# A change to a kernel

A Trainium2 kernel in Tile for eight cores. Each change is traced through the code before it is run; then its result is given, and at the end why.

## The inputs

From the reference program:

~~~python
D_MODEL = 1024
BATCH = 1
SEQ = 1024
DEPTH = 1
PLE_DIM = 256
GRID_W = 64
H_DIFF = 4
DH_DIFF = 64
DV_DIFF = 2 * DH_DIFF
H_NA = 8
DH_NA = 64
WIN_R = 8
WIN_C = 16
N_BUCKETS = 32
MAX_DIST = 128
Q_BLOCK = 128
W_A = H_DIFF * DV_DIFF
W_B = H_NA * DH_NA
D_MIX = W_A + W_B
SPLITS = (
    2 * H_DIFF * DH_DIFF,
    2 * H_DIFF * DH_DIFF,
    W_A,
    W_A,
    W_B,
    W_B,
    W_B,
    W_B,
)
D_IN = sum(SPLITS)
EPS = 1e-6
NEG = -1e30
kernel_name = "hybrid_diffattn_natten_encoder_layer"
_first_inputs = setup_float32
_narrow_inputs = setup_float32
~~~

The reference program's inputs, by name, type and shape, before any split over the cores:

~~~text
x: bfloat16 [1, 1024, 1024]
p: bfloat16 [1, 1, 1024, 256]
norm_g: bfloat16 [1, 1024]
w_in: bfloat16 [1, 1024, 4096]
w_out: bfloat16 [1, 1024, 1024]
q_norm_a: bfloat16 [1, 64]
k_norm_a: bfloat16 [1, 64]
lam_q1: bfloat16 [1, 64]
lam_k1: bfloat16 [1, 64]
lam_q2: bfloat16 [1, 64]
lam_k2: bfloat16 [1, 64]
subln_g: bfloat16 [1, 128]
t5_bias: bfloat16 [32, 4]
q_norm_b: bfloat16 [1, 64]
k_norm_b: bfloat16 [1, 64]
na_rpb: bfloat16 [1, 8, 15, 31]
w_ple_gate: bfloat16 [1, 1024, 1024]
w_ple_proj: bfloat16 [1, 256, 1024]
~~~

## The kernel

This version passes the check below. Parts that the changes do not touch are left out, as marked.

~~~python
import ml_dtypes
import numpy as np
import concourse.bass as bass
import concourse.tile as tile
from concourse import mybir
from concourse.libnrt import PhysicalAddress, get_dma_mask_from_physical, logical_to_physical_core_id
from contextlib import ExitStack
F32 = mybir.dt.float32
BF16 = mybir.dt.bfloat16
F16 = mybir.dt.float16
ACT = mybir.ActivationFunctionType
ALU = mybir.AluOpType
GROUPS = [list(range(8))]
# ... lines 14 to 24 left out
        "p": (None, None, ("core_a", "core_b", "hbm"), None),
        "t5_bias": (None, ("core_a", "core_b")),
        "na_rpb": (None, ("core_a", "core_b", "hbm"), None, None),
    }
def _onehot():
    m = np.zeros((32, 2048), np.float32)
    rel = np.arange(2048) - 1024
    rel[0] = -1023
    bucket = np.zeros(2048, np.int64)
    for start, b in BUCKET_STARTS:
        bucket[rel >= start] = b
    m[bucket, np.arange(2048)] = 1.0
    return m
def _na_masks():
    col = np.zeros((128, 2, 40), np.float32)
    row = np.zeros((128, 12), np.float32)
    for ri in range(4):
        for ci in range(32):
            q = ri * 32 + ci
            for half, base in ((0, max(ci - 8, 0)), (1, min(ci, 24))):
                for cj in range(40):
                    if not base <= cj < base + 16:
                        col[q, half, cj] = NEG
            for j in range(12):
                if not 0 <= j - ri < 8:
                    row[q, j] = NEG
    return np.concatenate([col.reshape(128, 80), row], axis=1)
def kernel(tc, ins, outs):
    nc = tc.nc
    out = outs[0]
    x = ins["x"][0]
    w_in = ins["w_in"][0]
    w_out = ins["w_out"][0]
    w_gate = ins["w_ple_gate"][0]
    w_proj = ins["w_ple_proj"][0]
    p_in = ins["p"][0, 0]
    onehot_d = nc.inline_tensor(_onehot().astype(ml_dtypes.bfloat16), name="onehot")
    blk = np.kron(np.eye(2), np.ones((64, 64))).astype(np.float32)
    cst_d = nc.inline_tensor(np.concatenate([np.eye(128), blk, _na_masks()], axis=1).astype(ml_dtypes.bfloat16), name="cst_d")
    pid = nc.partition_id()
    head = pid // 2
    half = pid % 2
    LW = 1984
    l_dram = nc.dram_tensor("l_line", (128, LW), BF16)
    rpb_dram = nc.dram_tensor("rpb_line", (32, 560), BF16)
    with ExitStack() as es:
        cst = es.enter_context(tc.sbuf_pool(name="cst", bufs=1))
        wk = es.enter_context(tc.sbuf_pool(name="wk", bufs=2))
        ps = es.enter_context(tc.psum_pool(name="ps", bufs=2))
        nc.scalar.preload_act_table_set("natural_log_exp_and_others")
        def bank(shape, dt=F32, name="b"):
            return ps.tile(shape, dt, tag="b", bufs=4, name=name)
        def pair(shape, dt=F32, name="a"):
            return ps.tile(shape, dt, tag="a", bufs=2, name=name)
        wv = w_in.rearrange("(c p) n -> p c n", p=128)
        xr = cst.tile([128, 1024], BF16, name="xr")
        nc.sync.dma_start(out=xr[:], in_=x[:, :])
        grow = cst.tile([128, 1024], BF16, name="grow")
        nc.scalar.dma_start(out=grow[:], in_=ins["norm_g"][0:1, :].to_broadcast([128, 1024]))
        consts = cst.tile([128, 348], BF16, name="consts")
        nc.scalar.dma_start(out=consts[:], in_=cst_d[:, :])
        zrow = cst.tile([32, 64], BF16, name="zrow")
        nc.gpsimd.memset(zrow[:], 0.0)
        nc.gpsimd.dma_start(out=rpb_dram[:, 0:32], in_=zrow[:, 0:32])
        nc.gpsimd.dma_start(out=rpb_dram[:, 497:560], in_=zrow[:, 0:63])
        nc.gpsimd.dma_start(out=rpb_dram[:, 32:497], in_=ins["na_rpb"][0].rearrange("h a b -> h (a b)").to_broadcast([32, 465]))
        po = cst.tile([128, 256], BF16, name="po")
        nc.sync.dma_start(out=po[:], in_=p_in[:, :])
        wos = cst.tile([128, 1024], BF16, name="wos")
        wB = cst.tile([128, 8, 256], BF16, name="wB")
        wA = cst.tile([128, 8, 512], BF16, name="wA")
# ... lines 96 to 104 stand in the diff
        nc.gpsimd.dma_start(out=t5_t[:], in_=ins["t5_bias"][:, :])
        gvec = cst.tile([128, 4], BF16, name="gvec")
        for t, nm, lo in ((2, "q_norm_b", 0), (2, "k_norm_b", 64), (1, "k_norm_a", 0), (1, "k_norm_a", 64),
                          (0, "q_norm_a", 0), (0, "q_norm_a", 64)):
            nc.gpsimd.dma_start(out=gvec[lo:lo + 64, t:t + 1], in_=ins[nm][0].rearrange("(p o) -> p o", o=1))
        t4 = cst.tile([128, 12, 48], BF16, name="t4")
        for ri in range(4):
# ... lines 112 to 126 stand in the diff
        eps_t = cst.tile([128, 1], F32, name="eps_t")
        nc.vector.memset(eps_t[:], EPS)
        epss_t = cst.tile([128, 1], F32, name="epss_t")
        nc.vector.memset(epss_t[:], EPS * 2.0 ** -80)
        sh_t = cst.tile([128, 1], F32, name="sh_t")
        nc.vector.memset(sh_t[:], float(-40 * np.log(2.0)))
        one_t = cst.tile([128, 1], F32, name="one_t")
        nc.vector.memset(one_t[:], 1.0)
        zero_t = cst.tile([128, 1], F32, name="zero_t")
        nc.vector.memset(zero_t[:], 0.0)
        ones_b = cst.tile([128, 640], BF16, name="ones_b")
        nc.vector.memset(ones_b[:], 1.0)
        qb = cst.tile([128, 1024], F16, name="qb")
        kb = cst.tile([128, 1024], F16, name="kb")
        ka = cst.tile([128, 1024], F16, name="ka")
        q1 = cst.tile([128, 512], F16, name="q1")
        q2 = cst.tile([128, 512], F16, name="q2")
        nc.vector.memset(qb[64:128, :], 0.0)
        nc.vector.memset(kb[64:128, :], 0.0)
        nc.vector.memset(q1[64:128, :], 0.0)
        nc.vector.memset(q2[0:64, :], 0.0)
        prn = [[cst.tile([128, 360 if t in (0, 3) else 480], BF16, name="prn%d%d" % (t, c)) for c in range(2)] for t in range(4)]
        for c in range(2):
            nc.gpsimd.memset(prn[0][c][:, 320:360], 0.0)
# ... lines 151 to 157 stand in the diff
        xTa, xTb = xTab[:, 0], xTab[:, 1]
        rstd = cst.tile([128, 1], F32, name="rstd")
        sqx = wk.tile([128, 1024], BF16, tag="prd0", name="sqx")
        nc.scalar.activation(sqx[:], xr[:], ACT.Square, bias=zero_t[:], accum_out=rstd[:])
        xg = wk.tile([128, 1024], F32, tag="nsd", name="xg")
        nc.vector.tensor_tensor(xg[:], xr[:], grow[:], ALU.mult)
        nc.scalar.activation(rstd[:], rstd[:], ACT.Ln, bias=eps_t[:], scale=1.0 / 1024)
        nc.scalar.activation(rstd[:], rstd[:], ACT.Exp, bias=zero_t[:], scale=-0.5)
        xs = [cst.tile([128, 512], F16, name="xs%d" % h) for h in range(2)]
        xn = [cst.tile([128, 4, 128], F16, name="xn%d" % h) for h in range(2)]
        nc.vector.tensor_scalar(xs[0][:], xg[:, 0:512], rstd[:, 0:1], None, ALU.mult)
        nc.scalar.activation(xs[1][:], xg[:, 512:1024], ACT.Copy, scale=rstd[:, 0:1])
        for h in range(2):
            pt = bank([128, 4, 128], F16, name="pt")
            for c in range(4):
                nc.tensor.transpose(pt[:, c, :], xs[h][:, 128 * c:128 * (c + 1)], identh[:])
            if h:
                nc.scalar.copy(xn[h][:], pt[:])
            else:
                nc.vector.tensor_copy(xn[h][:], pt[:])
        with tc.collective(replica_groups=GROUPS, shared_outs=[xTa, xTb], sems=2) as cc:
            ia = cc.remote_dma_broadcast_einops(xTa.rearrange("p r c t -> p r (c t)"), xn[0][:].rearrange("p c t -> p (c t)"), remote_sem=cc.sems[0], repeat="R p f -> S p R f")
# ... lines 180 to 185 stand in the diff
        for j in range(4):
            lps = bank([128, 512], name="lps")
            nc.tensor.matmul(lps[:], lhsT=t5_b[:], rhs=onehot_b[:, 512 * j:512 * (j + 1)], start=True, stop=True)
            if j % 2:
                nc.scalar.copy(lrow[:, 512 * j:512 * (j + 1)], lps[:])
            else:
                nc.vector.tensor_copy(lrow[:, 512 * j:512 * (j + 1)], lps[:])
        woT = cst.tile([128, 8, 128], BF16, name="woT")
        xrT = cst.tile([128, 8, 128], BF16, name="xrT")
        pT = cst.tile([128, 2, 128], BF16, name="pT")
        def transposed(dst, src, n):
            tp = bank([128, n, 128], BF16, name="tp")
            for c in range(n):
                nc.tensor.transpose(tp[:, c, :], src[:, 128 * c:128 * (c + 1)], ident)
# ... lines 200 to 214 stand in the diff
        nc.sync.dma_start(out=wp[:], in_=w_proj.rearrange("(c p) n -> p c n", p=128))
        wo = cst.tile([128, 8, 1024], BF16, name="wo")
        nc.sync.dma_start(out=wo[:], in_=w_out.rearrange("(c p) n -> p c n", p=128))
        bias_na = cst.tile([128, 2, 2, 12, 40], BF16, name="bias_na")
        for c in range(2):
            o = 8 if c == 0 else 0
            nc.vector.tensor_tensor(bias_na[:, c, 0], t4[:, :, o:o + 40],
                                    masks[:, 40 * c:40 * c + 40].unsqueeze(1).to_broadcast([128, 12, 40]), ALU.add)
            nc.vector.tensor_tensor(bias_na[:, c, 1], bias_na[:, c, 0],
                                    masks[:, 80:92].unsqueeze(2).to_broadcast([128, 12, 40]), ALU.add)
        gs = cst.tile([128, 4], F32, name="gs")
        nc.vector.tensor_scalar(gs[:, 0:1], gvec[:, 0:1], 0.125, None, ALU.mult)
        nc.vector.tensor_copy(gs[:, 1:2], gvec[:, 1:2])
        nc.vector.tensor_scalar(gs[0:64, 2:3], gvec[0:64, 2:3], 0.125, None, ALU.mult)
# ... lines 229 to 235 stand in the diff
            t, cc_ = xTc(c)
            return t[:, 4 * sh:4 * sh + 4, cc_, :]
        def xown(c):
            t, cc_ = xTc(c)
            return t[:, :, cc_, bass.ds(half * 64, 64)]
        def acc(pp, w, col, rhs_of, cs):
            for c in cs:
                nc.tensor.matmul(pp, lhsT=w[:, c, col:col + 128], rhs=rhs_of(c), start=(c == 0), stop=(c == 7))
        vz = cst.tile([128, 1024], BF16, name="vz")
        zbs = cst.tile([64, 1024], BF16, name="zbs")
        va = cst.tile([128, 8, 128], BF16, name="va")
        zas = cst.tile([128, 512], F32, name="zas")
        vbn = cst.tile([128, 8, 2, 64], BF16, name="vbn")
        vst = cst.tile([64, 8, 2, 120], BF16, name="vst")
        vg = vz[0:64].rearrange("d (r c) -> d r c", c=64)
        CH = (0, 3, 6, 9, 4, 7, 10, 13)
        pq = [bank([128, 512], name="pq") for _ in range(2)]
        pv_ = [bank([128, 512], name="pv_") for _ in range(2)]
        HI, LO = range(0, 4), range(4, 8)
        for sh in range(2):
            acc(pq[sh][:], wB, 0, lambda c: xhalf(c, sh), HI)
        for sh in range(2):
            acc(pv_[sh][:], wB, 128, lambda c: xhalf(c, sh), HI)
        spb = pair([128, 2, 512], name="spb")
        sqs = [wk.tile([128, 512], BF16, tag="sqn", name="sqn") for _ in range(2)]
        for sh in range(2):
            acc(pq[sh][:], wB, 0, lambda c: xhalf(c, sh), LO)
            nc.scalar.activation(sqs[sh][:], pq[sh][:], ACT.Square, bias=zero_t[:])
        for sh in range(2):
            acc(pv_[sh][:], wB, 128, lambda c: xhalf(c, sh), LO)
            nc.tensor.matmul(spb[:, sh, :], lhsT=blk_b, rhs=sqs[sh][:], start=True, stop=True)
        nc.vector.tensor_copy(vz[:, 0:512], pv_[0][:])
        def rsqrt(src, scale=1.0 / 64):
            rs = wk.tile([128, 512], F32, tag="rsn", name="rsn")
            nc.scalar.activation(rs[:], src, ACT.Ln, bias=eps_t[:], scale=scale)
            nc.scalar.activation(rs[:], rs[:], ACT.Exp, bias=zero_t[:], scale=-0.5)
            return rs
        def scaled(dst, pp, gv, rs, lo, hi, f=lambda a: a):
            nc.vector.scalar_tensor_tensor(dst, f(pp[lo:hi]), gv[lo:hi], f(rs[lo:hi]), ALU.mult, ALU.mult)
        for sh in range(2):
            rs = rsqrt(spb[:, sh, :])
            for c in range(2):
                dst = qb[0:64].rearrange("d (t c r w) -> d t c r w", t=4, c=2, r=4)[:, 2 * sh:2 * sh + 2, c]
                scaled(dst, pq[sh], gqb8, rs, 0, 64, lambda a: a.rearrange("d (t r c w) -> d t r c w", t=2, c=2, r=4)[:, :, :, c])
            scaled(kb[0:64, 512 * sh:512 * (sh + 1)], pq[sh], gqb8, rs, 64, 128)
        nc.scalar.copy(vz[:, 512:1024], pv_[1][:])
        for k, r in enumerate(CH):
            for c in range(2):
                nc.gpsimd.tensor_copy(vst[:, k, c].rearrange("d (r c) -> d r c", c=40), vg[:, r:r + 3, 24 * c:24 * c + 40])
        yb = cst.tile([64, 1024], BF16, name="yb")
        kg = kb[:].rearrange("d (r c) -> d r c", c=64)
        ROWS = ((0, 8, 4, 0, (0, 1, 2), 0), (0, 11, 0, 1, (0, 1, 2, 3), 0),
                (4, 15, 0, 1, (4, 5, 6, 7), 0), (8, 16, 0, 0, (5, 6, 7), 40))
        N = [{} for _ in range(4)]
        def na_scores(t):
            lo, hi, jr, kind, chunks, lead = ROWS[t]
            nk = (hi - lo) * 40
            sp = pair([128, 2, 512], name="sna")
            N[t]["sp"] = sp
            for c in range(2):
                nc.tensor.matmul(sp[:, c, 0:nk].rearrange("q (r c) -> q r c", c=40),
                                 lhsT=qb[:, 256 * t + 128 * c:256 * t + 128 * c + 128],
                                 rhs=kg[:, lo:hi, 24 * c:24 * c + 40], start=True, stop=True)
        def na_soft(t):
            lo, hi, jr, kind, chunks, lead = ROWS[t]
            nr = hi - lo
            nk = nr * 40
            l = wk.tile([128, 2], F32, tag="lna", name="lna")
            for c in range(2):
                ns = wk.tile([128, 440], F32, tag="nsna", name="nsna")
                mx = wk.tile([128, 1], F32, tag="mxna", name="mxna")
                nc.vector.tensor_tensor_reduce(out=ns[:, 0:nk], in0=N[t]["sp"][:, c, 0:nk],
                                               in1=bias_na[:, c, kind, jr:jr + nr, :].rearrange("q r c -> q (r c)"),
                                               scale=-1.0, scalar=3e38, op0=ALU.add, op1=ALU.min, accum_out=mx[:])
                nc.scalar.activation(prn[t][c][:, lead:lead + nk], ns[:, 0:nk], ACT.Exp, bias=mx[:], scale=-1.0, accum_out=l[:, c:c + 1])
            N[t]["l"] = l
        def na_diag(t):
            rl = wk.tile([128, 2], F32, tag="rlna", name="rlna")
            nc.vector.reciprocal(rl[:], N[t]["l"][:])
            dg = wk.tile([128, 2, 128], BF16, tag="dgna", name="dgna")
            for c in range(2):
                nc.vector.tensor_scalar(dg[:, c, :], ident, rl[:, c:c + 1], None, ALU.mult)
            N[t]["dg"] = dg
        def na_flip(t):
            nch = len(ROWS[t][4])
            pts = wk.tile([128, 2, 4, 128], BF16, tag="ptsna", name="ptsna")
            for c in range(2):
                ptp = bank([128, 4, 128], name="ptna")
                for j in range(nch):
                    nc.tensor.matmul(ptp[0:120, j, :], lhsT=prn[t][c][:, 120 * j:120 * j + 120], rhs=N[t]["dg"][:, c, :], start=True, stop=True)
                if c:
                    nc.scalar.copy(pts[0:120, c, 0:nch, :], ptp[0:120, 0:nch, :])
                else:
                    nc.vector.tensor_copy(pts[0:120, c, 0:nch, :], ptp[0:120, 0:nch, :])
            N[t]["pts"] = pts
        def na_av(t):
            chunks = ROWS[t][4]
            op = bank([64, 2, 128], name="ona")
            for c in range(2):
                for j, k in enumerate(chunks):
                    nc.tensor.matmul(op[:, c, :], lhsT=vbn[0:120, k, c, :], rhs=N[t]["pts"][0:120, c, j, :], start=(j == 0), stop=(j == len(chunks) - 1))
            for c in range(2):
                yv = yb[:].rearrange("d (r c) -> d r c", c=64)[:, 4 * t:4 * t + 4, 32 * c:32 * c + 32]
                zv = zbs[:].rearrange("d (r c) -> d r c", c=64)[:, 4 * t:4 * t + 4, 32 * c:32 * c + 32]
                nc.vector.tensor_tensor(yv, op[:, c].rearrange("d (r c) -> d r c", c=32), zv, ALU.mult)
        def b_values(g):
            pvt = bank([128, 4, 2, 64], BF16, name="pvt")
            for j in range(4):
                for c in range(2):
                    nc.tensor.transpose(pvt[0:120, j, c, :], vst[:, 4 * g + j, c], ident[0:64, 0:64])
            nc.vector.tensor_copy(vbn[0:120, 4 * g:4 * g + 4], pvt[0:120])
        def silu(dst, src, lo, hi, n, dt):
            zc = wk.tile([128, n], dt, tag="zc", name="zc")
            nc.vector.tensor_scalar(zc[lo:hi], src, -60.0, None, ALU.max)
            e = wk.tile([128, n], F32, tag="nsd", name="se")
            nc.scalar.activation(e[lo:hi], zc[lo:hi], ACT.Exp, bias=zero_t[lo:hi], scale=-1.0)
# ... lines 352 to 452 stand in the diff
            d["pr"].append(pr)
        def d_diag(i):
            d = D[i]
            rl = wk.tile([128, 2], F32, tag="rld", name="rld")
            nc.vector.reciprocal(rl[:], d["l"][:])
            d["dg"] = []
            for m in range(2):
                dg = wk.tile([128, 128], BF16, tag="dgd%d" % m, name="dgd")
                if m:
                    nc.vector.tensor_scalar(dg[:], ident, rl[:, m:m + 1], neglam[:, 0:1], ALU.mult, ALU.mult)
                else:
                    nc.vector.tensor_scalar(dg[:], ident, rl[:, m:m + 1], None, ALU.mult)
                d["dg"].append(dg)
# ... lines 466 to 496 stand in the diff
        wogs = cst.tile([128, 1024], BF16, name="wogs")
        wog = cst.tile([128, 8, 1024], BF16, tag="xT", name="wog")
        SL = (slice(0, 512), slice(512, 1024))
        def side_wog(n):
            pw = bank([128, 512], name="pw")
            for c in range(8):
                nc.tensor.matmul(pw[:], lhsT=woT[:, c, :], rhs=wg[:, c, SL[n]], start=(c == 0), stop=(c == 7))
            if n:
# ... lines 505 to 535 stand in the diff
            for c in range(8):
                nc.tensor.matmul(pg[:, n, :], lhsT=xrT[:, c, :], rhs=wg[:, c, SL[n]], start=(c == 0), stop=False)
        for n in range(2):
            nc.tensor.matmul(pout[:, n, :], lhsT=ident, rhs=xr[:, SL[n]], start=True, stop=False)
            for h in range(4):
                nc.tensor.matmul(pout[:, n, :], lhsT=rbc[:, h, :], rhs=wo[:, 4 + h, SL[n]], start=False, stop=False)
            for h in range(4):
                nc.tensor.matmul(pg[:, n, :], lhsT=rbc[:, h, :], rhs=wog[:, 4 + h, SL[n]], start=False, stop=False)
        ra = cst.tile([128, 8, 64], BF16, name="ra")
        with tc.collective(replica_groups=GROUPS, shared_outs=[ra[:]], sems=1) as cc:
            i1 = cc.remote_dma_broadcast_einops(ra[:], ya[:].rearrange("p (s f) -> p s f", s=8), remote_sem=cc.sems[0], rearrange="R p S f -> S p R f")
            cc.wait_inc(cc.sems[0], i1, acquire=[ra[:]])
        every_t = cst.tile([128, 2, 8, 512], BF16, tag="wg", name="every")
        every = [every_t[:, n] for n in range(2)]
        ots = [cst.tile([128, 512], BF16, name="ot%d" % n) for n in range(2)]
        for n in range(2):
            for h in range(4):
                nc.tensor.matmul(pg[:, n, :], lhsT=ra[:, 2 * h:2 * h + 2, :], rhs=wog[:, h, SL[n]], start=False, stop=(h == 3))
            for h in range(4):
                nc.tensor.matmul(pout[:, n, :], lhsT=ra[:, 2 * h:2 * h + 2, :], rhs=wo[:, h, SL[n]], start=False, stop=(h == 3))
            e = wk.tile([128, 512], F32, tag="rsn", name="e")
            nc.scalar.activation(e[:], pg[:, n, :], ACT.Sigmoid, bias=zero_t[:])
            nc.vector.tensor_tensor(e[:], e[:], pj[n][:], ALU.mult)
            nc.vector.tensor_tensor(ots[n][:], e[:], pout[:, n, :], ALU.add)
        ov = out[0].rearrange("(r p) f -> p r f", r=8)
        with tc.collective(replica_groups=GROUPS, shared_outs=[every[0], every[1]], sems=2) as cc:
            for arm in tc.SwitchCoreId([mybir.EngineType.Pool, mybir.EngineType.SP], n=128):
                rank = arm.logical % 8
                src = arm.pa.phys
                dst = logical_to_physical_core_id(arm.logical - rank)
                pa = PhysicalAddress.from_phys(dst)
                mask = get_dma_mask_from_physical(src, dst)
                for n in range(2):
                    cc.remote_dma(every[n][:, rank, :], ots[n][:], remote_sem=cc.sems[n], pid=pa.pnc, routing_id=pa.rid, dma_engine_mask=mask)
                if rank == 0:
                    total = sum(bin(get_dma_mask_from_physical(logical_to_physical_core_id(arm.logical + r), src)).count("1") for r in range(8))
                    for n in range(2):
                        cc.wait_inc(cc.sems[n], total, acquire=[every[n]])
                    for n in range(2):
                        nc.sync.dma_start(out=ov[:, :, SL[n]], in_=every[n])
~~~

## The check

Each version is built for the chip and then run in the instruction-level simulator with its race detector on. The run must end, and the outputs must be finite and agree with the reference within bounds. A version can fail by a data race, a semaphore race, a deadlock, NaN or inf, wrong values, a read of memory that it has not written, or a refusal by the build. The simulator fills memory that was never written with NaN and refuses most reads of bytes that still belong to an earlier tile. Tile gives a tile its slot at its first write; tiles of one tag take their slots in the order in which the code first writes them, while other ready work may be reordered; a deadlock over slots is found when the kernel is built.

## Change 1, to the kernel above

~~~diff
--- before.py
+++ after.py
@@ -96,9 +96,6 @@
         for dst, src in ((0, 2048), (64, 2560), (128, 3072), (192, 3584)):
             nc.sync.dma_start(out=wB[:, :, dst:dst + 64], in_=wv[:, :, bass.ds(pid * 64 + src, 64)])
         KA, VA, QA, ZA = 0, 128, 256, 384
-        def load_wA(dst, src):
-            nc.sync.dma_start(out=wA[:, :, dst:dst + 128], in_=wv[:, :, bass.ds(head * 128 + src, 128)])
-        nc.sync.dma_start(out=wos[:], in_=w_out[bass.ds(pid * 128, 128), :])
         onehot_b = cst.tile([32, 2048], BF16, name="onehot_b")
         nc.gpsimd.dma_start(out=onehot_b[:], in_=onehot_d[:, :])
         t5_t = cst.tile([32, 1], BF16, name="t5_t")
@@ -112,15 +109,6 @@
             off = 32 + (3 - ri) * 31 + 15 - 8
             rb = rpb_dram[0:1, off:off + 1]
             nc.sync.dma_start(out=t4[32 * ri:32 * ri + 32], in_=bass.AP(rb.tensor, rb.offset, [[559, 32], [31, 12], [1, 48]]))
-        load_wA(KA, 512)
-        load_wA(VA, 1024)
-        load_wA(QA, 0)
-        load_wA(ZA, 1536)
-        gsub = cst.tile([128, 1], BF16, name="gsub")
-        nc.sync.dma_start(out=gsub[:], in_=ins["subln_g"][0].rearrange("(p o) -> p o", o=1))
-        lam_in = cst.tile([128, 4, 64], BF16, name="lam_in")
-        for j, nm in enumerate(("lam_q1", "lam_k1", "lam_q2", "lam_k2")):
-            nc.sync.dma_start(out=lam_in[:, j, :], in_=ins[nm][0:1, :].to_broadcast([128, 64]))
         ident = consts[:, 0:128]
         blk_b = consts[:, 128:256]
         masks = consts[:, 256:348]
@@ -151,7 +139,7 @@
             nc.gpsimd.memset(prn[1][c][:, 440:480], 0.0)
             nc.gpsimd.memset(prn[2][c][:, 440:480], 0.0)
             nc.gpsimd.memset(prn[3][c][:, 0:40], 0.0)
-        es.enter_context(tc.manual_schedule(engines={mybir.EngineType.PE, mybir.EngineType.Activation, mybir.EngineType.DVE}))
+        es.enter_context(tc.manual_schedule(engines={mybir.EngineType.PE, mybir.EngineType.Activation, mybir.EngineType.DVE, mybir.EngineType.Pool}))
         identh = cst.tile([128, 128], F16, name="identh")
         nc.vector.tensor_copy(identh[:], ident)
         xTab = cst.tile([128, 2, 8, 4, 128], F16, tag="xT", name="xTab")
@@ -180,6 +168,13 @@
             ib = cc.remote_dma_broadcast_einops(xTb.rearrange("p r c t -> p r (c t)"), xn[1][:].rearrange("p c t -> p (c t)"), remote_sem=cc.sems[1], repeat="R p f -> S p R f")
             cc.wait_inc(cc.sems[0], ia, acquire=[xTa])
             cc.wait_inc(cc.sems[1], ib, acquire=[xTb])
+        for dst, src in ((KA, 512), (QA, 0), (VA, 1024), (ZA, 1536)):
+            nc.gpsimd.dma_start(out=wA[:, :, dst:dst + 128], in_=wv[:, :, bass.ds(head * 128 + src, 128)])
+        gsub = cst.tile([128, 1], BF16, name="gsub")
+        nc.gpsimd.dma_start(out=gsub[:], in_=ins["subln_g"][0].rearrange("(p o) -> p o", o=1))
+        lam_in = cst.tile([128, 4, 64], BF16, name="lam_in")
+        for j, nm in enumerate(("lam_q1", "lam_k1", "lam_q2", "lam_k2")):
+            nc.gpsimd.dma_start(out=lam_in[:, j, :], in_=ins[nm][0:1, :].to_broadcast([128, 64]))
         t5_b = cst.tile([32, 128], BF16, name="t5_b")
         nc.vector.tensor_copy(t5_b[:], t5_t[:].to_broadcast([32, 128]))
         lrow = cst.tile([128, 2048], BF16, tag="lrow", name="lrow")
@@ -200,15 +195,15 @@
             nc.vector.tensor_copy(dst[:], tp[:])
         transposed(xrT, xr, 8)
         transposed(pT, po, 2)
-        transposed(woT, wos, 8)
         warm = bank([128, 512], name="warm")
-        for _ in range(5):
+        for _ in range(3):
             nc.tensor.matmul(warm[:], lhsT=ones_b[:, 0:128], rhs=ones_b[:, 128:640], start=True, stop=True)
         nc.sync.dma_start(out=l_dram[:, :], in_=lrow[:, bass.ds(64 - 64 * half, LW)])
         strip = cst.tile([128, 1792], BF16, name="strip")
         for lo, off in ((0, 192), (64, 64 * LW + 64)):
             base = l_dram[0:1, 0:1]
             nc.sync.dma_start(out=strip[lo:lo + 64], in_=bass.AP(base.tensor, base.offset + off, [[LW - 1, 64], [1, 1792]]))
+        nc.sync.dma_start(out=wos[:], in_=w_out[bass.ds(pid * 128, 128), :])
         wg = cst.tile([128, 8, 1024], BF16, tag="wg", name="wg")
         nc.sync.dma_start(out=wg[:], in_=w_gate.rearrange("(c p) n -> p c n", p=128))
         wp = cst.tile([128, 2, 1024], BF16, name="wp")
@@ -229,7 +224,6 @@
         nc.vector.tensor_copy(gs[64:128, 2:3], gvec[64:128, 2:3])
         gqa8, gkaf, gqb8 = gs[:, 0:1], gs[:, 1:2], gs[:, 2:3]
         gsub8 = cst.tile([128, 1], F32, name="gsub8")
-        nc.vector.tensor_scalar(gsub8[:], gsub[:], 0.8, None, ALU.mult)
         def xTc(c):
             return (xTa if c < 4 else xTb), c % 4
         def xhalf(c, sh):
@@ -352,101 +346,88 @@
             nc.scalar.activation(e[lo:hi], e[lo:hi], ACT.Ln, bias=one_t[lo:hi])
             nc.scalar.activation(e[lo:hi], e[lo:hi], ACT.Exp, bias=zero_t[lo:hi], scale=-1.0)
             nc.gpsimd.tensor_tensor(dst, zc[lo:hi], e[lo:hi], ALU.mult)
-        def va_rows(g):
-            pv = bank([128, 4, 128], name="pv")
-            for j in range(4):
+        VP = {}
+        def va_mm(g, part):
+            if part == 0:
+                VP[g] = bank([128, 4, 128], name="pv")
+            for j in (2 * part, 2 * part + 1):
                 for c in range(8):
                     t, cc_ = xTc(c)
-                    nc.tensor.matmul(pv[:, j, :], lhsT=t[:, 4 * g + j, cc_, :], rhs=wA[:, c, VA:VA + 128], start=(c == 0), stop=(c == 7))
-                if j == 1:
-                    yield
-            nc.scalar.copy(va[:, 4 * g:4 * g + 4, :], pv[:])
-            yield
-        pka = pair([128, 2, 512], name="pka")
-        acc(pka[:, 0, :], wA, KA, lambda c: xhalf(c, 0), range(8))
-        na_scores(0)
-        sq0 = wk.tile([128, 512], BF16, tag="sqn", name="sqn")
-        nc.scalar.activation(sq0[:], pka[:, 0, :], ACT.Square, bias=zero_t[:])
-        acc(pka[:, 1, :], wA, KA, lambda c: xhalf(c, 1), range(8))
-        na_soft(0)
-        sq1 = wk.tile([128, 512], BF16, tag="sqn", name="sqn")
-        nc.scalar.activation(sq1[:], pka[:, 1, :], ACT.Square, bias=zero_t[:])
-        spk = [bank([128, 512], name="spk") for _ in range(2)]
-        for sh, sq in enumerate((sq0, sq1)):
-            nc.tensor.matmul(spk[sh][:], lhsT=blk_b, rhs=sq[:], start=True, stop=True)
-        na_scores(1)
-        na_diag(0)
-        rs0 = rsqrt(spk[0][:])
-        na_soft(1)
-        b_values(0)
-        V0, V1 = va_rows(0), va_rows(1)
-        na_flip(0)
-        next(V0)
-        rs1 = rsqrt(spk[1][:])
-        scaled(ka[:, 0:512], pka[:, 0, :], gkaf, rs0, 0, 128)
-        scaled(ka[:, 512:1024], pka[:, 1, :], gkaf, rs1, 0, 128)
-        na_diag(1)
-        silu(zbs[:], vz[64:128, :], 64, 128, 1024, BF16)
-        na_scores(2)
-        next(V0)
-        na_flip(1)
-        na_soft(2)
-        b_values(1)
-        next(V1)
-        na_av(0)
-        na_scores(3)
-        na_diag(2)
-        na_av(1)
-        na_soft(3)
-        na_flip(2)
-        next(V1)
-        na_diag(3)
-        na_av(2)
-        pqa = bank([128, 512], name="pqa")
-        acc(pqa[:], wA, QA, xown, range(8))
-        na_flip(3)
-        sqq = wk.tile([128, 512], BF16, tag="sqn", name="sqn")
-        nc.scalar.activation(sqq[:], pqa[:], ACT.Square, bias=zero_t[:])
-        na_av(3)
-        spq = bank([128, 512], name="spq")
-        pza = bank([128, 512], name="pza")
-        nc.tensor.matmul(spq[:], lhsT=blk_b, rhs=sqq[:], start=True, stop=True)
-        acc(pza[:], wA, ZA, xown, range(8))
-        rsq = rsqrt(spq[:])
-        scaled(q1[0:64], pqa, gqa8, rsq, 0, 64)
-        scaled(q2[64:128], pqa, gqa8, rsq, 64, 128)
+                    nc.tensor.matmul(VP[g][:, j, :], lhsT=t[:, 4 * g + j, cc_, :], rhs=wA[:, c, VA:VA + 128], start=(c == 0), stop=(c == 7))
+        def va_out(g):
+            nc.scalar.copy(va[:, 4 * g:4 * g + 4, :], VP[g][:])
+        K = {}
+        def ka_mm(sh):
+            if sh == 0:
+                K["p"] = pair([128, 2, 512], name="pka")
+            acc(K["p"][:, sh, :], wA, KA, lambda c: xhalf(c, sh), range(8))
+        def ka_sq(sh):
+            K["sq", sh] = wk.tile([128, 512], BF16, tag="sqn", name="sqk")
+            nc.scalar.activation(K["sq", sh][:], K["p"][:, sh, :], ACT.Square, bias=zero_t[:])
+        def ka_sum(sh):
+            K["sp", sh] = bank([128, 512], name="spk")
+            nc.tensor.matmul(K["sp", sh][:], lhsT=blk_b, rhs=K["sq", sh][:], start=True, stop=True)
+        def ka_rs(sh):
+            K["rs", sh] = rsqrt(K["sp", sh][:])
+        def ka_out(sh):
+            scaled(ka[:, 512 * sh:512 * (sh + 1)], K["p"][:, sh, :], gkaf, K["rs", sh], 0, 128)
+        def qa_mm():
+            K["q"] = bank([128, 512], name="pqa")
+            acc(K["q"][:], wA, QA, xown, range(8))
+        def qa_sq():
+            K["qsq"] = wk.tile([128, 512], BF16, tag="sqn", name="sqq")
+            nc.scalar.activation(K["qsq"][:], K["q"][:], ACT.Square, bias=zero_t[:])
+        def qa_sum():
+            K["qs"] = bank([128, 512], name="spq")
+            nc.tensor.matmul(K["qs"][:], lhsT=blk_b, rhs=K["qsq"][:], start=True, stop=True)
+        def qa_rs():
+            K["qr"] = rsqrt(K["qs"][:])
+        def qa_out():
+            scaled(q1[0:64], K["q"], gqa8, K["qr"], 0, 64)
+            scaled(q2[64:128], K["q"], gqa8, K["qr"], 64, 128)
+        def za_mm():
+            K["z"] = bank([128, 512], name="pza")
+            acc(K["z"][:], wA, ZA, xown, range(8))
+        def za_silu():
+            silu(zas[:], K["z"][:], 0, 128, 512, F32)
+        def zb_silu():
+            silu(zbs[:], vz[64:128, :], 64, 128, 1024, BF16)
+        rbc = cst.tile([128, 4, 128], BF16, name="rbc")
         rb_ = cst.tile([64, 8, 128], BF16, name="rb_")
-        with tc.collective(replica_groups=GROUPS, shared_outs=[rb_[:]], sems=1) as cc:
-            i2 = cc.remote_dma_broadcast_einops(rb_[:], yb[:].rearrange("d (s f) -> d s f", s=8), remote_sem=cc.sems[0], rearrange="R p S f -> S p R f")
-            cc.wait_inc(cc.sems[0], i2, acquire=[rb_[:]])
-        rbc = cst.tile([128, 4, 128], BF16, name="rbc")
-        rv = rb_[:].rearrange("d (h e) f -> d h e f", e=2)
-        nc.sync.dma_start(out=rbc[0:64], in_=rv[:, :, 0])
-        nc.sync.dma_start(out=rbc[64:128], in_=rv[:, :, 1])
-        lp = cst.tile([128, 2], F32, name="lp")
-        for j in range(2):
-            scr = wk.tile([128, 64], F32, tag="lamscr", name="lamscr")
-            nc.vector.tensor_tensor_reduce(out=scr[:], in0=lam_in[:, 2 * j, :], in1=lam_in[:, 2 * j + 1, :], scale=1.0, scalar=0.0,
-                                           op0=ALU.mult, op1=ALU.add, accum_out=lp[:, j:j + 1])
-        le = cst.tile([128, 2], F32, name="le")
-        nc.scalar.activation(le[:], lp[:], ACT.Exp, bias=zero_t[:])
+        def send_yb():
+            with tc.collective(replica_groups=GROUPS, shared_outs=[rb_[:]], sems=1) as cc:
+                i2 = cc.remote_dma_broadcast_einops(rb_[:], yb[:].rearrange("d (s f) -> d s f", s=8), remote_sem=cc.sems[0], rearrange="R p S f -> S p R f")
+                cc.wait_inc(cc.sems[0], i2, acquire=[rb_[:]])
+            rv = rb_[:].rearrange("d (h e) f -> d h e f", e=2)
+            nc.sync.dma_start(out=rbc[0:64], in_=rv[:, :, 0])
+            nc.sync.dma_start(out=rbc[64:128], in_=rv[:, :, 1])
         neglam = cst.tile([128, 1], F32, name="neglam")
-        nc.vector.tensor_sub(neglam[:], le[:, 1:2], le[:, 0:1])
-        nc.vector.tensor_scalar(neglam[:], neglam[:], 0.2, None, ALU.subtract)
-        nc.vector.tensor_scalar(neglam[:], neglam[:], 2.0 ** 96, -2.0 ** 96, ALU.min, ALU.max)
+        def lam_all():
+            nc.vector.tensor_scalar(gsub8[:], gsub[:], 0.8, None, ALU.mult)
+            lp = cst.tile([128, 2], F32, name="lp")
+            for j in range(2):
+                scr = wk.tile([128, 64], F32, tag="lamscr", name="lamscr")
+                nc.vector.tensor_tensor_reduce(out=scr[:], in0=lam_in[:, 2 * j, :], in1=lam_in[:, 2 * j + 1, :], scale=1.0, scalar=0.0,
+                                               op0=ALU.mult, op1=ALU.add, accum_out=lp[:, j:j + 1])
+            le = cst.tile([128, 2], F32, name="le")
+            nc.scalar.activation(le[:], lp[:], ACT.Exp, bias=zero_t[:])
+            nc.vector.tensor_sub(neglam[:], le[:, 1:2], le[:, 0:1])
+            nc.vector.tensor_scalar(neglam[:], neglam[:], 0.2, None, ALU.subtract)
+            nc.vector.tensor_scalar(neglam[:], neglam[:], 2.0 ** 96, -2.0 ** 96, ALU.min, ALU.max)
         ya = cst.tile([128, 512], BF16, name="ya")
         D = [{} for _ in range(4)]
+        def d_qk(i, m):
+            D[i]["sp", m] = pair([128, 1024], name="sd")
+            for j in range(2):
+                nc.tensor.matmul(D[i]["sp", m][:, 512 * j:512 * (j + 1)], lhsT=(q1, q2)[m][:, 128 * i:128 * (i + 1)], rhs=ka[:, 512 * j:512 * (j + 1)], start=True, stop=True)
         def d_soft(i, m):
             d = D[i]
             if m == 0:
                 d["l"] = wk.tile([128, 2], F32, tag="ld", name="ld")
                 d["pr"] = []
-            sp = pair([128, 1024], name="sd")
-            for j in range(2):
-                nc.tensor.matmul(sp[:, 512 * j:512 * (j + 1)], lhsT=(q1, q2)[m][:, 128 * i:128 * (i + 1)], rhs=ka[:, 512 * j:512 * (j + 1)], start=True, stop=True)
             ns = wk.tile([128, 1024], F32, tag="nsd", name="nsd")
             mx = wk.tile([128, 1], F32, tag="mxd", name="mxd")
-            nc.vector.tensor_tensor_reduce(out=ns[:], in0=sp[:], in1=strip[:, 768 - 256 * i:1792 - 256 * i],
+            nc.vector.tensor_tensor_reduce(out=ns[:], in0=d["sp", m][:], in1=strip[:, 768 - 256 * i:1792 - 256 * i],
                                            scale=-1.0, scalar=3e38, op0=ALU.add, op1=ALU.min, accum_out=mx[:])
             pr = wk.tile([128, 1024], BF16, tag="prd%d" % m, name="prd")
             nc.scalar.activation(pr[:], ns[:], ACT.Exp, bias=mx[:], scale=-1.0, accum_out=d["l"][:, m:m + 1])
@@ -466,31 +447,34 @@
             d["at"] = wk.tile([128, 8, 128], BF16, tag="at", name="at")
         def d_flip(i, g):
             d = D[i]
-            ptp = bank([128, 4, 128], name="ptd")
+            d["pt", g] = bank([128, 4, 128], name="ptd")
             for j in range(4):
                 kc = 4 * g + j
                 for m in range(2):
-                    nc.tensor.matmul(ptp[:, j, :], lhsT=d["pr"][m][:, 128 * kc:128 * (kc + 1)], rhs=d["dg"][m][:], start=(m == 0), stop=(m == 1))
-            if g and i % 2:
-                nc.vector.tensor_copy(d["at"][:, 4 * g:4 * g + 4, :], ptp[:])
+                    nc.tensor.matmul(d["pt", g][:, j, :], lhsT=d["pr"][m][:, 128 * kc:128 * (kc + 1)], rhs=d["dg"][m][:], start=(m == 0), stop=(m == 1))
+        def d_ev(i, g, eng):
+            d = D[i]
+            if eng:
+                nc.vector.tensor_copy(d["at"][:, 4 * g:4 * g + 4, :], d["pt", g][:])
             else:
-                nc.scalar.copy(d["at"][:, 4 * g:4 * g + 4, :], ptp[:])
+                nc.scalar.copy(d["at"][:, 4 * g:4 * g + 4, :], d["pt", g][:])
+        O = {}
         def d_av(i):
-            d = D[i]
-            d["o"] = bank([128, 256], name="o")
+            if i % 2 == 0:
+                O["o"] = bank([128, 512], name="o")
             for kc in range(8):
-                nc.tensor.matmul(d["o"][:, 0:128], lhsT=va[:, kc, :], rhs=d["at"][:, kc, :], start=(kc == 0), stop=(kc == 7))
-            d["sq"] = wk.tile([128, 128], BF16, tag="sqs", name="sqs")
-            nc.scalar.activation(d["sq"][:], d["o"][:, 0:128], ACT.Square, bias=zero_t[:], scale=2.0 ** -40)
-        def d_norm(i):
-            d = D[i]
-            sl = slice(128 * i, 128 * (i + 1))
-            o, sp = d["o"][:, 0:128], d["o"][:, 128:256]
-            nc.tensor.matmul(sp, lhsT=ones_b[:, 0:128], rhs=d["sq"][:], start=True, stop=True)
-            rs = wk.tile([128, 128], F32, tag="rss", name="rss")
+                nc.tensor.matmul(O["o"][:, 128 * (i % 2):128 * (i % 2) + 128], lhsT=va[:, kc, :], rhs=D[i]["at"][:, kc, :], start=(kc == 0), stop=(kc == 7))
+        def d_sq():
+            O["sq"] = wk.tile([128, 256], BF16, tag="sqs", name="sqs")
+            nc.scalar.activation(O["sq"][:], O["o"][:, 0:256], ACT.Square, bias=zero_t[:], scale=2.0 ** -40)
+        def d_norm(h):
+            sl = slice(256 * h, 256 * (h + 1))
+            o, sp = O["o"][:, 0:256], O["o"][:, 256:512]
+            nc.tensor.matmul(sp, lhsT=ones_b[:, 0:128], rhs=O["sq"][:], start=True, stop=True)
+            rs = wk.tile([128, 256], F32, tag="rss", name="rss")
             nc.scalar.activation(rs[:], sp, ACT.Ln, bias=epss_t[:], scale=1.0 / 128)
             nc.scalar.activation(rs[:], rs[:], ACT.Exp, bias=sh_t[:], scale=-0.5)
-            zm = wk.tile([128, 128], F32, tag="zm", name="zm")
+            zm = wk.tile([128, 256], F32, tag="zm", name="zm")
             nc.vector.scalar_tensor_tensor(zm[:], sp, 2.0 ** 48, zas[:, sl], ALU.is_lt, ALU.mult)
             nc.vector.scalar_tensor_tensor(zm[:], o, gsub8[:, 0:1], zm[:], ALU.mult, ALU.mult)
             nc.vector.tensor_tensor(ya[:, sl], zm[:], rs[:], ALU.mult)
@@ -505,31 +489,101 @@
                 nc.scalar.copy(wogs[:, SL[n]], pw[:])
             else:
                 nc.vector.tensor_copy(wogs[:, SL[n]], pw[:])
+        def send_wog():
+            with tc.collective(replica_groups=GROUPS, shared_outs=[wog[:]], sems=1) as cc:
+                inc = cc.remote_dma_broadcast_einops(wog[:], wogs[:], remote_sem=cc.sems[0], repeat="R p f -> S p R f")
+                cc.wait_inc(cc.sems[0], inc, acquire=[wog[:]])
+        ka_mm(0)
+        na_scores(0)
+        ka_sq(0)
+        ka_mm(1)
+        na_soft(0)
+        na_scores(1)
+        qa_mm()
+        na_diag(0)
+        ka_sq(1)
+        na_soft(1)
+        ka_sum(0)
+        ka_sum(1)
+        na_flip(0)
+        b_values(0)
+        ka_rs(0)
+        qa_sq()
+        va_mm(0, 0)
+        ka_out(0)
+        na_diag(1)
+        ka_rs(1)
+        qa_sum()
+        na_scores(2)
+        na_flip(1)
+        ka_out(1)
+        zb_silu()
+        na_soft(2)
+        va_mm(0, 1)
+        va_out(0)
+        qa_rs()
+        na_scores(3)
+        b_values(1)
+        qa_out()
+        na_av(0)
+        na_diag(2)
+        va_mm(1, 0)
+        na_soft(3)
+        d_qk(0, 0)
+        na_av(1)
+        na_flip(2)
+        va_mm(1, 1)
         d_soft(0, 0)
+        d_qk(0, 1)
+        va_out(1)
+        na_diag(3)
+        na_av(2)
+        na_flip(3)
+        lam_all()
+        za_mm()
         d_soft(0, 1)
+        d_qk(1, 0)
+        na_av(3)
+        send_yb()
+        d_soft(1, 0)
+        transposed(woT, wos, 8)
+        d_diag(0)
+        d_flip(0, 0)
+        d_flip(0, 1)
+        d_ev(0, 0, 0)
+        d_qk(1, 1)
+        d_soft(1, 1)
         side_wog(0)
-        silu(zas[:], pza[:], 0, 128, 512, F32)
-        d_diag(0)
-        d_soft(1, 0)
+        d_ev(0, 1, 1)
+        d_qk(2, 0)
+        d_av(0)
+        za_silu()
         side_wog(1)
-        with tc.collective(replica_groups=GROUPS, shared_outs=[wog[:]], sems=1) as cc:
-            inc = cc.remote_dma_broadcast_einops(wog[:], wogs[:], remote_sem=cc.sems[0], repeat="R p f -> S p R f")
-            cc.wait_inc(cc.sems[0], inc, acquire=[wog[:]])
-        for i in range(4):
+        send_wog()
+        for i in range(1, 4):
+            if i < 3:
+                d_soft(i + 1, 0)
+            d_diag(i)
             d_flip(i, 0)
+            d_flip(i, 1)
+            d_ev(i, 0, 0)
             if i < 3:
+                d_qk(i + 1, 1)
                 d_soft(i + 1, 1)
-            d_flip(i, 1)
-            if i < 3:
-                d_diag(i + 1)
+            if i < 2:
+                d_qk(i + 2, 0)
+            d_ev(i, 1, 1)
             d_av(i)
-            if i < 2:
-                d_soft(i + 2, 0)
-            d_norm(i)
+            if i == 1:
+                d_sq()
+            if i == 2:
+                d_norm(0)
         pj = [bank([128, 512], name="pj%d" % n) for n in range(2)]
         for n in range(2):
             for c in range(2):
                 nc.tensor.matmul(pj[n][:], lhsT=pT[:, c, :], rhs=wp[:, c, SL[n]], start=(c == 0), stop=(c == 1))
+        d_sq()
+        d_norm(1)
         pg = pair([128, 2, 512], name="pg")
         pout = pair([128, 2, 512], name="pout")
         for n in range(2):
~~~

### Trace

1. Hunks in order.
 - `load_wA` and the early `wos` load leave the sync queue.
 - The early `wA`, `gsub` and `lam_in` loads leave it too.
 - `manual_schedule` gains the Pool engine.
 - `wA`, `gsub` and `lam_in` are loaded by `nc.gpsimd.dma_start` after the first collective.
 - `transposed(woT, wos, 8)` leaves its place, warm matmuls go from 5 to 3, and `wos` is loaded after `strip`.
 - The `gsub8` write moves into `lam_all`.
 - The straight-line A/B section becomes functions (`ka_*`, `qa_*`, `za_*`, `send_yb`, `lam_all`), `va_rows` becomes `va_mm` and `va_out`, and `d_qk` is split from `d_soft`, with tags "a" (2 slots), "b" (4 slots), sqn, rsn, nsd.
 - `d_flip` is split from `d_ev`. `d_av`, `d_sq`, `d_norm` share a dict `O`, with one bank [128, 512] per two heads; sqs, rss, zm grow to 256 columns.
 - A hand-ordered call list replaces the old one, with `send_wog`.

2. Loads on Pool. Does any consumer precede its writer? `wA` is written before `ka_mm(0)` in code. `gsub` and `lam_in` are written before `lam_all()`, and `wos` before `transposed(woT, wos, 8)`. `xr` is already loaded by plain DMA into a BF16 tile, and the bf16 weights need no cast. `gsub8` is written in `lam_all()` ahead of `d_norm`, and `neglam` is written there ahead of `d_diag(0)`. Each name has a writer before its first reader.

3. Pool order. Its compute order is: `vst` copies, the `zb_silu` multiply, then the `za_silu` multiply. If the collectives also sit on Pool, `send_yb` comes between the two multiplies. `yb` depends on `vst` and `zbs`, both earlier. `zas` is first needed by `d_norm`, and nothing that feeds `send_yb` needs it. `send_wog` follows `za_silu`, whose input `K["z"]` comes from `za_mm`, earlier on TensorE. This order has no cycle.

4. Tag "a". The slots run spb, pka, then sna0 in spb's slot.
 - sna1 needs sna0 free: `na_soft(0)` stands before `na_scores(1)`, and pka keeps the other slot until `ka_out(1)`.
 - sna2 follows `na_soft(1)`.
 - sna3 follows `ka_out(1)`.
 - sd(0,0) follows `na_soft(2)`, sd(0,1) follows `na_soft(3)`, sd(1,0) follows `d_soft(0,0)`, and sd(1,1) follows `d_soft(0,1)`.
 - In the loop at i=1, `d_qk(2,1)` follows `d_soft(1,1)`, and `d_qk(3,0)` follows `d_soft(2,0)`.
 Two slots suffice.

5. Tag "b", four slots. Is there a tight spot at `na_flip(0)`? Live are pqa, spk0, spk1 and ptna c0. The c1 bank has to wait for c0's evacuation, `nc.vector.tensor_copy(pts[0:120, c, 0:nch, :], ...)`. That copy follows `na_diag(0)` and `na_soft(1)` on VectorE, neither of which waits for c1. pvt of `b_values(0)` then takes c1's slot after the ScalarE copy, which precedes `ka_rs(0)` there. `va_mm(0,0)` and `qa_sum` find pvt's slot and spk0's slot free. Later live sets (pv1, ona0, ona1, pt; then pza, ptd0, ptd1, pw) each have a release earlier in the orders. No stall appears.

6. Tags nsd, ptsna, xT. With two nsd slots, the `zb_silu` buffer is released by the Pool multiply, and each ns by its Exp. pts(2) follows `na_av(0)`, and pts(3) follows `na_av(1)`. `wog` shares "xT" with `xTab` (16384 bytes each). The `cst.tile(... tag="xT", name="wog")` call now stands before the last `xTab` reads, but the slot is taken at first write, in `send_wog()`, which follows `za_mm()`. That closes.

7. The shared `O` dict. `d_av` says `if i % 2 == 0: O["o"] = bank([128, 512], name="o")`, and `d_norm` reads `O["o"]` when it is called. Trips by hand:
 - `d_av(0)`: bank X, columns 0:128 written.
 - i=1: `d_av(1)` writes X columns 128:256. Its `start` clears bits of the bank, not data, as the Trainium skill's PSUM page states, so head 0's finished columns survive. Then `d_sq()` reads X[0:256] into `O["sq"]`.
 - i=2: `d_av(i)` is called first. 2 % 2 == 0, so `O["o"]` becomes a new tile Y, and only Y[:, 0:128] is written. Then `if i == 2: d_norm(0)`.
 Does `d_norm(0)` still see X? It runs `o, sp = O["o"][:, 0:256], O["o"][:, 256:512]`, which resolves to Y.

8. Following `d_norm(0)`: the ones matmul writes Y[:, 256:512] from `O["sq"]` of heads 0 and 1. The Ln and Exp read those written columns. Then `nc.vector.scalar_tensor_tensor(zm[:], o, gsub8[:, 0:1], zm[:], ALU.mult, ALU.mult)` reads Y[:, 0:256]. Columns 0:128 hold head 2. Columns 128:256 were written by no instruction on tile Y: `d_av(3)`, their only writer, comes in the next trip, and TensorE, VectorE and ScalarE are held to code order. Y sits in a reused "b" slot, so the bytes are those of an earlier tile such as a ptd or pw bank.

9. Could a dependency pull `d_av(3)` ahead of that read? No: `d_flip(3, ...)` and `d_av(3)` are issued at i=3, after the `d_norm(0)` calls, and the read comes first in the trace. It can only be ordered before that write.

10. Were the read allowed, `ya[:, 0:256]` would hold head 2's product in head 0's columns, so the values would be wrong as well. The second call, `d_sq()` then `d_norm(1)` after the loop, uses Y with both halves written and is consistent. X is last read by `d_sq`, so its release is early and causes no stall.

11. Remaining places. In `d_norm` the first `scalar_tensor_tensor` takes sp (PSUM) with zas (SBUF), and the second takes o (PSUM) with zm, so there is one PSUM input each. The output [128, 256] fits `ya[:, sl]`. Growth of sqs, rss and zm is 2.5 KiB per partition over two buffers. The full SBUF total is not formed here.

12. Weighing. The scheduling, slot and Pool questions close. One fault is certain on every schedule: at i=2 the first `d_norm` reads columns 128:256 of the fresh "o" bank before anything has written them for that tile. The forecast is a refused read of unwritten, stale PSUM, met before the wrong values could reach the output.

Verdict before the run: it reads memory that it has not written, or goes out of bounds (chance of passing: 4 in 100).

### Result

The version read memory that it had not written, or went out of bounds.

~~~text
concourse.bass_interp.WorkerFailure: Worker process crashed during simulation: 1 (exit code 1), 2 (exit code 1), 3 (exit code 1), 4 (exit code 1), 5 (exit code 1), 6 (exit code 1), 7 (exit code 1), 8 (exit code 1)
Worker 1 raised RuntimeError: Attempt to read data for psum tensor o_913 (id: 59) accessed memory that's potentially conflicting with
- ptd_840 (line 76, id: 53)
(The other workers' errors are in this exception's `raised`, and on stderr.)
~~~

## Trying a fix

Steps 7 and 8 found this fault. On worker 1, o_913 (id 59) is the bank they call Y, read by d_norm(0) at columns 128:256. The conflicting ptd_840 (id 53, line 76, likely the bank helper) is the earlier d_flip tile that owned those bytes.

~~~diff
--- before.py
+++ after.py
@@ -466,9 +466,10 @@
                 nc.tensor.matmul(O["o"][:, 128 * (i % 2):128 * (i % 2) + 128], lhsT=va[:, kc, :], rhs=D[i]["at"][:, kc, :], start=(kc == 0), stop=(kc == 7))
         def d_sq():
+            O["done"] = O["o"]
             O["sq"] = wk.tile([128, 256], BF16, tag="sqs", name="sqs")
             nc.scalar.activation(O["sq"][:], O["o"][:, 0:256], ACT.Square, bias=zero_t[:], scale=2.0 ** -40)
         def d_norm(h):
             sl = slice(256 * h, 256 * (h + 1))
-            o, sp = O["o"][:, 0:256], O["o"][:, 256:512]
+            o, sp = O["done"][:, 0:256], O["done"][:, 256:512]
             nc.tensor.matmul(sp, lhsT=ones_b[:, 0:128], rhs=O["sq"][:], start=True, stop=True)
             rs = wk.tile([128, 256], F32, tag="rss", name="rss")
~~~

d_sq records the bank it squares, so d_norm(0) normalises heads 0 and 1 from X, and d_norm(1) takes Y with both halves written. X now lives until d_norm(0), beside Y. Three other b slots serve the ptd tiles, each released by an earlier d_ev, so no cycle appears. The main risk is a second fault in the final collectives or the output values, which the crash hid. Chance of passing: 87 in 100.

The patched version passed the check.

The run confirms the rebinding as the fault; the patched version was not run on a chip. The patch cures it and keeps the call order and the whole change. It gives up X's early release: that slot of tag "b" now stays held until `d_norm(0)`. While X and Y are both held, two other slots of that tag remain, not three; the code first writes no ptd tile between `d_av(2)` and `d_norm(0)`. What the try calls heads 0 and 1 are query blocks 0 and 1 of one head. Counting the printed lines puts line 76 in `bank`, as guessed. `O["sq"]` is shared the same way, and holds only while the second `d_sq()` follows `d_norm(0)`.

## Why change 1 failed

The closure looks the dict entry up when it is called, not when the tile was made, and the loop calls `d_av(i)` before `if i == 2: d_norm(0)`. The rule that refuses the read is the simulator's: it refuses most reads of bytes that still belong to an earlier tile, this one among them. A chip would be harmed too (not run): by the code, `ya[:, 0:256]` would take values of query block 2 in block 0's columns and stale data in block 1's. The earlier kernel was protected by a `d["o"]` of its own for each block.

The trace in hindsight. Steps 7 and 8 decided it. Step 8's guess of "a ptd or pw bank" is settled as ptd.

Step 11 counted right: "Growth of sqs, rss and zm is 2.5 KiB per partition over two buffers". From 128 to 256 columns, sqs gains 256 bytes, rss 512 and zm 512, which is 1280 per buffer and 2560 over two. Step 8 is false in one clause: Ln reads the written columns of `sp`, but Exp reads `rs` in SBUF. Step 1 is false where it lets the `wos` load leave the sync queue: it is still issued by `nc.sync.dma_start`, only later. Steps 1, 7, 8 and 10 are false where they call the index `i` a head: a core has one head (`head = pid // 2`), and `(q1, q2)[m][:, 128 * i:128 * (i + 1)]` picks a block of 128 of its queries. None of these slips bears on the verdict.

Step 3 rested on a conditional placing of collectives on Pool, and step 11 left the SBUF total open. The patched version, with the same tags and call order, settles the slot and space doubts, and the Pool-order doubt for the simulator only.

To carry over. When per-iteration handles move into a shared dict and a consumer is deferred past the next producer, run the calls by hand and check which tile the key names at the moment of each read.
